# A change to a kernel

A Trainium2 kernel in Tile. Each change is traced through the code before it is run; then its result is given, and at the end why.

## The inputs

From the reference program:

~~~python
D_MODEL = 1024
BATCH = 1
SEQ = 1024
DEPTH = 1
DEC_BATCH = 1
DEC_SEQ = 64
PAST_LEN = 1024
CHUNK = 64
EPS = 1e-6
N_BRANCH = 3
POOL_WINDOWS = (2, 4, 8, 16)
POOL_GROUPS = 4
POOL_GW = D_MODEL // 8
D_A = POOL_GROUPS * POOL_GW
POOL_HIST = 16 - 1
SGU_LEN = 128
SGU_GROUPS = 4
D_B = D_MODEL // 2
SGU_GW = D_B // SGU_GROUPS
GLA_HEADS = 4
GLA_DK = D_MODEL // 2 // GLA_HEADS
GLA_DV = D_MODEL // GLA_HEADS
D_CK = GLA_HEADS * GLA_DK
D_CV = GLA_HEADS * GLA_DV
GLA_RANK = 16
GLA_NORMALIZER = 16.0
GLA_BLOCK = CHUNK // 4
SPLIT_SIZES = (D_A, D_A, D_B, D_B, D_B, D_CK, D_CK, D_CV, D_CV, GLA_RANK, N_BRANCH * D_MODEL)
D_IN = 2 * D_A + 3 * D_B + 2 * D_CK + 2 * D_CV + GLA_RANK + N_BRANCH * D_MODEL
kernel_name = "hybrid_pool_sgu_gla_streaming_step"
_drawn_inputs = setup_inputs
def setup_inputs(seed: int = 0) -> dict:
    key = jax.random.key(seed)
    ks = jax.random.split(key, 26)
    nrm = lambda k, shape, s: jax.random.normal(k, shape, jnp.float32) * s
    D = D_MODEL
    return {
        "x_prompt": nrm(ks[0], (BATCH, SEQ, D), 1.0),
        "x_sample": nrm(ks[1], (DEC_BATCH, DEC_SEQ, D), 1.0),
        "state_pool": nrm(ks[2], (DEPTH, DEC_BATCH, POOL_HIST, D_A), 1.0),
        "state_gla": nrm(ks[3], (DEPTH, DEC_BATCH, GLA_HEADS, GLA_DK, GLA_DV), 1.0),
        "c_prompt": nrm(ks[4], (BATCH, D), 1.0),
        "c_sample": nrm(ks[5], (DEC_BATCH, D), 1.0),
        "ada_w": nrm(ks[6], (DEPTH, D, 3 * D), 0.3 * D ** -0.5),
        "ada_b": nrm(ks[7], (DEPTH, 3 * D), 0.1),
        "pre_norm_g": 1.0 + nrm(ks[8], (DEPTH, D), 0.05),
        "post_norm_g": 1.0 + nrm(ks[9], (DEPTH, D), 0.05),
        "w_in": nrm(ks[10], (DEPTH, D, D_IN), D ** -0.5),
        "pool_w": nrm(ks[11], (DEPTH, POOL_GROUPS, POOL_GW, POOL_GW), POOL_GW ** -0.5),
        "pool_scale": 1.0 + nrm(ks[12], (DEPTH, D_A), 0.1),
        "sgu_norm_g": 1.0 + nrm(ks[13], (DEPTH, D_B), 0.05),
        "sgu_w": nrm(ks[14], (DEPTH, SGU_GROUPS, SGU_LEN, SGU_LEN), SGU_LEN ** -0.5),
        "sgu_b": 1.0 + nrm(ks[15], (DEPTH, SGU_GROUPS, SGU_LEN), 0.1),
        "gla_wa2": nrm(ks[16], (DEPTH, GLA_RANK, D_CK), GLA_RANK ** -0.5),
        "gla_ba": nrm(ks[17], (DEPTH, D_CK), 0.1),
        "gla_norm_g": 1.0 + nrm(ks[18], (DEPTH, GLA_DV), 0.05),
        "w_oa": nrm(ks[19], (DEPTH, D_A, D), D_A ** -0.5),
        "w_ob": nrm(ks[20], (DEPTH, D_B, D), D_B ** -0.5),
        "w_oc": nrm(ks[21], (DEPTH, D_CV, D), D_CV ** -0.5),
        "w_out": nrm(ks[22], (DEPTH, D, D), D ** -0.5),
    }
def setup_inputs(seed=0):
    import zlib
    import numpy as np
    out = dict(_drawn_inputs(seed))
    spreads = {}
    factors = {'state_pool': 5.544,
     'post_norm_g': 5.346,
     'pool_scale': 5.594,
     'sgu_b': 5.31,
     'gla_norm_g': 8.0}
    for name, (base, spread) in spreads.items():
        noise = np.random.default_rng([zlib.crc32(name.encode()), seed]).standard_normal(out[name].shape)
        drawn = base * np.exp(spread * noise) if base else spread * noise
        out[name] = __import__('jax').numpy.asarray(drawn.astype(out[name].dtype))
    for name, factor in factors.items():
        out[name] = (out[name] * factor).astype(out[name].dtype)
    return out
~~~

## The kernel

This version passes the check below. Parts that the changes do not touch are left out, as marked.

~~~python
from contextlib import ExitStack
from itertools import cycle
import concourse.bass as bass
import concourse.tile as tile
from concourse import mybir
from concourse._compat import with_exitstack
F32 = mybir.dt.float32
F32R = mybir.dt.float32r
BF16 = mybir.dt.bfloat16
U8 = mybir.dt.uint8
AF = mybir.ActivationFunctionType
ALU = mybir.AluOpType
AX = mybir.AxisListType
PSUM = bass.MemoryType.PSUM
P = 128
D = 1024
KB = D // P
TH = 512
NS = 64
SH = NS // 2
PC = TH + SH
CH = PC // 2
EPS = 1e-6
HIST = 15
LEVELS = (64, 32, 16, 8, 4, 2, 1)
WINDOWS = (2, 4, 8, 16)
O_A, O_GA, O_U, O_VB, O_GB = 0, 512, 1024, 1536, 2048
O_Q, O_K, O_VC, O_GC, O_ZLR, O_GM = 2560, 3072, 3584, 4608, 5632, 5648
UC = 256
BLK = PC + 16
AHEAD = 400
# ... lines 32 to 42 stand in the diff
    list(range(2, 16)),
    [16, 17, *range(18, 26), *range(42, 46)],
    [*range(26, 34), *range(46, 52)],
# ... lines 46 to 51 stand in the diff
    tc: tile.TileContext,
    x_prompt,
    x_sample,
    state_pool,
    state_gla,
# ... lines 57 to 76 left out
    cst_mask,
# ... lines 78 to 84 left out
):
    nc = tc.nc
    act, dve, pool, pe, sp = nc.scalar, nc.vector, nc.gpsimd, nc.tensor, nc.sync
    adaw, win, woa, wob, woc, wout = ada_w[0], w_in[0], w_oa[0], w_ob[0], w_oc[0], w_out[0]
    cpool = ctx.enter_context(tc.tile_pool(name="cpool", bufs=1))
    mpool = ctx.enter_context(tc.tile_pool(name="mpool", bufs=1))
    bpool = ctx.enter_context(tc.tile_pool(name="bpool", bufs=1))
    dpool = ctx.enter_context(tc.tile_pool(name="dpool", bufs=1, space=bass.MemoryType.DRAM))
    wpool = ctx.enter_context(tc.tile_pool(name="wpool", bufs=1))
    hpool = ctx.enter_context(tc.tile_pool(name="hpool", bufs=1))
    psum = ctx.enter_context(tc.tile_pool(name="psum", bufs=1, space=PSUM))
    first = ExitStack()
    c1pool = first.enter_context(tc.tile_pool(name="c1pool", bufs=1))
    serial = [0]
    cur = {}
    def nm(base):
        serial[0] += 1
        return f"{base}_{serial[0]}"
    def const(shape, dt, name):
        return cpool.tile(shape, dt, name=name, tag=name, bufs=1)
    def const1(shape, dt, name, bufs=1):
        return c1pool.tile(shape, dt, name=nm(name), tag=name, bufs=bufs)
    def dram(shape, name):
        return dpool.tile(shape, F32, name=name, tag=name, bufs=1)
    def stage(name, dt):
        return bpool.tile([P, BLK], dt, name=nm(name), tag="s", bufs=9)
    def blk(name, dt=F32):
        return cur["blk"](name, dt)
# ... lines 113 to 119 stand in the diff
        def take(name, dt=F32R):
            held.append(next(it))
            return make(held[-1], dt)
        take.held = held
        return take
    def ring(places, make=xslot):
        return taker(cycle(places), make)
    cur["blk"] = ring(range(NX))
    latest = {}
    def behind():
        es = ExitStack()
        for i in latest.values():
            es.enter_context(tc.issue_after(i.ins))
        return es
    def ahead():
        return tc.high_priority(AHEAD) if cur["ahead"] else behind()
    roles = {}
    def role(name, dt=F32):
        return roles[name](name, dt)[:, 0:TH]
    def small(n):
        return mpool.tile([P, 8], F32, name=nm("sm"), tag="small", bufs=14)
    def scratch():
        return mpool.tile([P, 512], BF16, name=nm("scr"), tag="scr", bufs=1)
    third = psum.tile([P, 2, 512], F32, name="third", tag="third", bufs=1)
    def apsum():
        return psum.tile([P, 512], F32, name=nm("aps"), tag="aps", bufs=2)
    def spsum():
        return psum.tile([P, 2, 512], F32, name=nm("sps"), tag="sps", bufs=2)
    def halves(ap):
        return ap.rearrange("p (c n) -> p c n", c=2)
    cf = const([P, NCF], F32, "cf")
    one = cf[:, 0:P]
    recip = cf[:, P : P + 64].rearrange("p (g w) -> p g w", g=4)
    ident = cf[:, P + 64 :]
    crows = blk("crows")[:16, 0:P]
    rows = blk("rows")[:46, 0:P]
    cols = const([P, 62], F32, "cols")
    def rows_in(*pairs):
        for dst, src in pairs:
# ... lines 159 to 166 left out
    ccv = const([P, 16], F32, "ccv")
    cc = const([P, KB, 2], F32, "cc")
    mod_a = const([P, KB, 2], F32, "mod_a")
    mod_b = const([P, KB, 2], F32, "mod_b")
# ... lines 171 to 173 left out
    def condition():
        ps = apsum()
# ... lines 176 to 179 left out
        dve.scalar_tensor_tensor(ccv, th_c, 1.0, c, op0=ALU.add, op1=ALU.mult)
        dve.tensor_scalar(
            cc, ccv.rearrange("p (s k) -> p k s", s=2), 0.5, None, op0=ALU.mult
# ... lines 183 to 192 left out
    def columns():
        ps = apsum()
        pe.transpose(ps[:, 0:46], rows, ident[0:46, 0:46])
        dve.tensor_copy(cols[:, 0:46], ps[:, 0:46])
        dve.tensor_scalar(pscale, cols[:, 32:36], 0.5, None, op0=ALU.mult)
        dve.tensor_scalar(glag, cols[:, 36:38], 0.5 * P ** -0.5, None, op0=ALU.mult)
    def rstd_of(dst, ss, n, scale, rowsn=P):
        dve.tensor_scalar(dst[:rowsn, :n], ss, scale, EPS, op0=ALU.mult, op1=ALU.add)
        return pool.tensor_tensor(dst[:rowsn, :n], dst[:rowsn, :n], nhalf[:rowsn, :n], op=ALU.pow)
# ... lines 202 to 207 stand in the diff
    z_gm = [dram([P, 2 * PC], f"z_gm{i}") for i in range(24)]
    z_ya = [dram([P, 2 * PC], f"z_ya{i}") for i in range(4)]
    z_yc = [dram([P, 2 * PC], f"z_yc{i}") for i in range(8)]
    z_gate = [[dram([P, 512], f"z_gate{i}{j}") for j in range(2)] for i in range(2)]
    z_ub = [dram([P, 2 * PC], f"z_ub{i}") for i in range(4)]
    z_m = [dram([P, 2 * PC], f"z_m{i}") for i in range(8)]
    z_yb = [dram([P, 2 * PC], f"z_yb{i}") for i in range(4)]
    later = []
    def put_later(dst, src):
        later.append([LATER, dst, src])
    def tick(steps=1):
        for e in later:
            e[0] -= steps
        while later and later[0][0] <= 0:
            _, dst, src = later.pop(0)
            sp.dma_start(dst, src)
    def store(dst, pc, t):
        put_later(dst[:, pc * PC : (pc + 1) * PC], t)
# ... lines 226 to 230 left out
    def x_load():
        hx = taker(range(18))
        for i in (8, 0, 1, 2, 3, 4, 5, 6, 7):
            m = NS if i == 8 else P
            xt = [hx("x", F32), hx("x", F32)]
            for j in range(2):
                sp.dma_start(xt[j][:m, 0:512], x_src(i)[:, j * 512 : (j + 1) * 512])
            xs.append((xt, m))
    def x_norm(tiles):
        for xt, m in tiles:
            ss = small(2)
# ... lines 242 to 266 left out
        ps = apsum()
# ... lines 268 to 429 left out
    def s_unit(src, c0, Bb, nkk, post, off=0, raw=None, feed=None):
# ... lines 431 to 443 left out
        def step(ps, w, name, kk, first):
            hi, lo = w
            bh, bl = Bb[name][kk]
            kw = {"skip_group_check": not first}
            for c in range(2):
                o = ps[:, c, 0:CH]
                cs = slice(c * CH, (c + 1) * CH)
                pe.matmul(o, hi[:, kk, :], bh[:, cs], start=(first and kk == 0), stop=False, **kw)
                pe.matmul(o, hi[:, kk, :], bl[:, cs], start=False, stop=False, **kw)
            for c in range(2):
                cs = slice(c * CH, (c + 1) * CH)
# ... lines 455 to 475 left out
        p1 = stage("p1", F32)
        act.copy(view(p1), vA)
        yield nkk
        if not feed:
            product(pB, s2, "T2", True)
        u2 = stage("u2", F32)
        dve.tensor_add(view(u2), view(p1), vB)
        yield nkk
        product(pA, A(0, 1), "B21", False)
        c11 = stage("c11", F32)
        act.copy(view(c11), vA)
        post(0, 0, c11)
        yield nkk
        s3 = sf(A(0, 0), A(1, 0), True)
        product(pB, s3, "T3", False)
        u3 = stage("u3", F32)
        dve.tensor_add(view(u3), view(p1), vB)
        yield nkk
        if not feed:
            pC = third
            product(pC, s1, "T1", True)
        vC = pC[:, :, 0:CH]
        dve.tensor_add(view(u3), view(u3), vC)
        yield nkk
# ... lines 500 to 502 left out
        yield nkk
        s4 = sf(A(0, 1), s2, True)
        product(pC, s4, "B22", False)
        dve.tensor_add(view(u2), view(u2), vC)
        post(0, 1, u2)
        post(1, 1, u3)
# ... lines 509 to 526 stand in the diff
        )
        dve.memset(wmT, 0.0)
        ps = apsum()
        wt = blk("sguw")
        sp.dma_start(
            wt[:, 0:512].rearrange("p (g j) -> p g j", g=4), sgu_w[0].rearrange("g i j -> i g j")
# ... lines 533 to 535 left out
        dve.copy_predicated(
            wmT,
            up_m.unsqueeze(1).broadcast_to([P, 4, P]),
            ps.rearrange("p (g i) -> p g i", g=4),
        )
        ht = blk("hist")
        sp.dma_start(ht[:HIST, 0:512], state_pool[0, 0])
        ps = apsum()
        for g in range(4):
            pe.transpose(
                ps[:, g * HIST : (g + 1) * HIST],
                ht[:HIST, g * P : (g + 1) * P],
                ident[:HIST, :HIST],
            )
        dve.tensor_copy(hist_s, ps[:, 0 : 4 * HIST].rearrange("p (g t) -> p g t", g=4))
    def decay_in():
        wa2 = late("wa2", F32R)[0:96, :]
        w3 = blk("w3")
        for i in range(6):
            sp.dma_start(w3[16 * i : 16 * i + 16, 0:512], gla_wa2[0])
        wz = blk("wz")[:, 0:P].rearrange("p (k n) -> p k n", k=KB)
        sp.dma_start(wz, win[:, O_ZLR : O_ZLR + 16].rearrange("(k p) n -> p k n", p=P))
# ... lines 558 to 564 stand in the diff
    def decay(wa2, wzs):
        acc = []
        for terms in ((("B11", 0),), (("B21", 1),), (("T1", 0), ("B22", 1))):
            ps = third if len(acc) == 2 else spsum()
            n = 0
            for name, odd in terms:
                for kk in range(4):
                    for part in Hb[name][kk]:
                        for c in range(2):
                            pe.matmul(
                                ps[0:32, c, 0:CH],
                                wzs[:, 2 * kk + odd, :],
                                part[:, c * CH : (c + 1) * CH],
# ... lines 578 to 581 left out
            acc.append(ps[0:32, :, 0:CH])
        d = blk("zd")[0:32, 0:PC]
        act.copy(halves(d), acc[0])
        z3 = []
        for p in range(2):
            z = blk("z")[0:32, 0:PC]
            dve.tensor_add(halves(z), halves(d), acc[1 + p])
            zz = (late("z3", F32R)[0:96, :], const1([96, SH], F32R, "z3s", 2))
# ... lines 590 to 594 left out
        yield 7.0
        def soft(items):
            ats = []
            for src, dst, bias in items:
                n = dst.shape[1]
# ... lines 600 to 603 left out
            for at in ats:
                last = act.activation(at, at, AF.Exp, scale=-1.0)
# ... lines 606 to 608 left out
            for at, (src, dst, bias) in zip(ats, items):
                dve.tensor_sub(dst, dst, at)
        for pair in range(2):
            items, las = [], []
            for head in (2 * pair, 2 * pair + 1):
                for p in range(2):
# ... lines 615 to 619 left out
                    la = blk("la")[:, 0:TH]
                    items.append((ps, la, ba_col[:, head : head + 1]))
                    las.append((head, p, la))
            soft(items)
            for head, p, la in las:
                bc = blk("bc")[:, 0:TH]
                for c in range(4):
                    cs = slice(c * P, (c + 1) * P)
                    dve.tensor_tensor_scan(
                        bc[:, cs], one, la[:, cs], 0.0, op0=ALU.mult, op1=ALU.add
                    )
                put_later(z_bc[head][:, p * TH : (p + 1) * TH], bc)
            yield 6.0
        ps = apsum()
        items = []
        las = blk("las")[:, 0 : 4 * NS]
        for head in range(4):
            for p in range(2):
                pe.matmul(
                    ps[:, head * NS + p * SH : head * NS + (p + 1) * SH],
                    wa2[:, head * P : (head + 1) * P],
                    z3[p][1],
                    start=True,
                    stop=True,
                )
# ... lines 645 to 655 stand in the diff
    def keep(dst):
        def post(i, p, t):
            store(dst[i], p, t[:, 0:PC])
        return post
    def post_v(head):
        def post(i, p, t):
# ... lines 662 to 664 left out
            vt = blk("vt")
            act.copy(vt[:, 0:512], ps)
            put_later(
                z_v[head][p][:, :, i * P : (i + 1) * P],
                vt[:, 0:512].rearrange("p (c d) -> p c d", c=4),
# ... lines 670 to 676 stand in the diff
    def silu2(t):
        th = blk("th")[:, 0:PC]
        act.activation(th, t, AF.Tanh, scale=0.5)
        dve.scalar_tensor_tensor(t, th, 1.0, t, op0=ALU.add, op1=ALU.mult)
    def post_gc(head):
        def post(i, p, t):
            silu2(t[:, 0:PC])
            store(z_gc[2 * head + i], p, t[:, 0:PC])
        return post
    def post_gm(b0):
        def post(i, p, t):
            act.activation(t[:, 0:PC], t[:, 0:PC], AF.Tanh, scale=0.5)
            store(z_gm[b0 + i], p, t[:, 0:PC])
        return post
    st = {}
    def run_sum(e, n, w):
        cur_, step, base = e, 1, 0
        while step < w:
            nx = blk("run")
            dve.tensor_add(
                nx[:, base + step : n], cur_[:, base + step : n], cur_[:, base : n - step]
            )
            cur_, base, step = nx, base + step, step * 2
        return cur_
# ... lines 701 to 707 stand in the diff
        def mean_minus(d, s, e, n, w):
            dve.scalar_tensor_tensor(
                d, s[:, HIST : HIST + n], 1.0 / w, e[:, HIST : HIST + n],
                op0=ALU.mult, op1=ALU.subtract,
            )
        def post(i, p, t):
# ... lines 714 to 716 left out
            if es is None:
                es = st["es", g] = const1([P, HIST + NS], F32, "es", 2)
                dve.tensor_copy(es[:, 0:HIST], hist_s[:, g, :])
            dve.tensor_copy(
                es[:, HIST + p * SH : HIST + (p + 1) * SH], t[:, HIST + TH : HIST + PC]
            )
            if p == 0:
                dve.memset(t[:, 0:HIST], 0.0)
                tail = st["tail", g] = const1([P, HIST], F32, "tail", 2)
                dve.tensor_copy(tail, t[:, TH : TH + HIST])
            else:
                dve.tensor_copy(t[:, 0:HIST], st.pop(("tail", g)))
                hist_out(new_pool_prompt, g, t[:, TH : TH + HIST])
            s = run_sum(t, HIST + TH, w)
            d = blk("d")
            mean_minus(d[:, 0:TH], s, t, TH, w)
            if p == 0:
                dve.tensor_mul(d[:, 0:16], s[:, HIST : HIST + 16], recip[:, g, :])
                dve.tensor_sub(d[:, 0:16], d[:, 0:16], t[:, HIST : HIST + 16])
# ... lines 736 to 739 left out
            if p == 1:
                st.pop(("es", g))
                hist_out(new_pool_sample, g, es[:, NS : NS + HIST])
# ... lines 743 to 755 left out
    def post_ga(unit):
        def post(i, p, t):
# ... lines 758 to 761 left out
            store(z_ya[g], p, t[:, 0:PC])
        return post
    def post_vb(unit):
        def post(i, p, t):
            g = 2 * unit + i
            gs = slice(g * P, (g + 1) * P)
            if not vtok:
                vtok.extend(xslot(i)[:, 0:512] for i in range(8))
                vtok.append(late("vtoks")[:NS, :])
            ps = apsum()
            for c in range(4):
                cs = slice(c * P, (c + 1) * P)
                pe.transpose(ps[:, cs], t[:, cs], ident)
            for c in range(4):
                cs = slice(c * P, (c + 1) * P)
                if c % 2:
                    dve.tensor_copy(vtok[4 * p + c][:, gs], ps[:, cs])
                else:
                    act.copy(vtok[4 * p + c][:, gs], ps[:, cs])
            ps = apsum()
            pe.transpose(ps[:SH, 0:P], t[:, TH:PC], ident)
            act.copy(vtok[8][p * SH : (p + 1) * SH, gs], ps[:SH, 0:P])
        return post
    vtok = []
    def layer_norm(v, m):
        s6 = small(6)
        dve.bn_stats(s6[:m, 0:6], v)
        mv = small(2)
        dve.bn_aggr(mv[:m, 0:2], s6[:m, 0:6])
        r = small(1)
        rstd_of(r, mv[:m, 1:2], 1, 1.0, m)
# ... lines 793 to 799 stand in the diff
        pool.tensor_mul(gv, vtok[8], gv)
        put_later(new_sgu_v_sample[0, 0], gv)
        ps = apsum()
        for g in range(4):
            pe.matmul(
# ... lines 805 to 810 left out
        for g in range(4):
            dve.scalar_tensor_tensor(
                ss[:, g, :],
# ... lines 814 to 816 left out
                op0=ALU.mult,
                op1=ALU.add,
            )
        yield 3.0
        for p in range(2):
            for c in range(4):
                layer_norm(vtok[4 * p + c], P)
                yield 1.0
            for g in range(4):
# ... lines 826 to 835 left out
                dve.scalar_tensor_tensor(
# ... lines 837 to 841 left out
                    op1=ALU.add,
                )
                dve.tensor_copy(t[:, TH:PC], ss[:, g, p * SH : (p + 1) * SH])
                y = load(z_ub[g], p * PC, PC, "ub", stage)
                pool.tensor_mul(t[:, 0:PC], t[:, 0:PC], y[:, 0:PC])
                store(z_yb[g], p, t[:, 0:PC])
                yield 1.5
# ... lines 849 to 852 left out
    def post_gb(unit):
        def post(i, p, t):
# ... lines 855 to 858 left out
            dve.scalar_tensor_tensor(t, t, 0.5, u[:, 0:PC], op0=ALU.mult, op1=ALU.mult)
            store(z_ub[g], p, t)
        return post
    def load(src, c0, n, name, alloc=None):
        t = (alloc or blk)(name, F32)
        sp.dma_start(t[:, 0:n], src[:, c0 : c0 + n])
        return t
    def level_factors(X, q, k, bc, W, s):
        def v(t):
            return t[:, :W].rearrange("p (b two s) -> p b two s", two=2, s=s)
        bv, xv, kv, qv = v(bc), v(X), v(k), v(q)
        ref = bv[:, :, 0, s - 1 : s].broadcast_to([P, W // (2 * s), s])
        dve.tensor_sub(xv[:, :, 1, :], bv[:, :, 1, :], ref)
        if s > 1:
            dve.tensor_sub(xv[:, :, 0, :], ref, bv[:, :, 0, :])
            act.activation(X[:, :W], X[:, :W], AF.Exp, scale=1.0 / 16)
            pool.tensor_mul(xv[:, :, 0, :], xv[:, :, 0, :], kv[:, :, 0, :])
        else:
# ... lines 877 to 882 stand in the diff
        E = small(nch)
        act.activation(E[:, 0:nch], bv[:, :, L - 1], AF.Exp, scale=1.0 / 16)
        kd, qd = role("kd"), role("qd")
        dve.tensor_sub(
            kd[:, :W].rearrange("p (c t) -> p c t", t=L),
            bv[:, :, L - 1 : L].broadcast_to([P, nch, L]),
            bv,
        )
        act.activation(kd[:, :W], kd[:, :W], AF.Exp, scale=1.0 / 16)
        pool.tensor_mul(kd[:, :W], kd[:, :W], k[:, :W])
        act.activation(qd[:, :W], bc[:, :W], AF.Exp, scale=1.0 / 16)
        pool.tensor_mul(qd[:, :W], qd[:, :W], q[:, :W])
        return E, kd, qd
    def snew():
        st["S"] = 1 - st.get("S", 1)
        return mpool.tile([P, 256], F32, name=nm("S"), tag=f"S{st['S']}", bufs=1)
    def rload(name, src, c0):
        return load(src, c0, TH, name, lambda name, dt: role(name))
    def gla(head, h):
        q = rload("q", z_q[head], h * PC)
        k = rload("k", z_k[head], h * PC)
        bc = rload("bc", z_bc[head], h * TH)
        v = []
        for j in range(2):
            t = role("v").rearrange("p (c d) -> p c d", c=2)
            sp.dma_start(t, z_v[head][h][:, 2 * j : 2 * j + 2, :])
            v += [t[:, 0, :], t[:, 1, :]]
        E, kd, qd = decayed(q, k, bc, TH, P)
        att = role("att").rearrange("p (c i) -> p c i", c=4)
        pool.memset(att, 0.0)
        yield 2.0
        ps = apsum()
        for c in range(4):
            pe.transpose(ps[:, c * P : (c + 1) * P], kd[:, c * P : (c + 1) * P], ident)
        ktok = role("ktok")
        act.copy(ktok, ps)
        for li, s in enumerate(LEVELS[:-1]):
            X = role("X")
            level_factors(X, q, k, bc, TH, s)
            ps = apsum()
            for c in range(4):
                xc = X[:, c * P : (c + 1) * P]
# ... lines 925 to 933 left out
            if s >= 32:
                for b in range(64 // s):
                    l, r = 2 * s * b, 2 * s * b + s
                    dve.tensor_copy(
                        att[l : l + s, :, r : r + s],
                        ps[l : l + s, :].rearrange("p (c i) -> p c i", c=4)[:, :, 0:s],
# ... lines 940 to 948 stand in the diff
        odd = role("X")[:, 0:256].rearrange("p (c b) -> p c b", c=4)
        dve.tensor_sub(odd, bv[:, :, :, 1], bv[:, :, :, 0])
        act.activation(odd, odd, AF.Exp, scale=1.0 / 16)
        dve.tensor_mul(odd, odd, q.rearrange("p (c b two) -> p c b two", c=4, two=2)[:, :, :, 1])
        for c2 in range(2):
            ps = apsum()[:, 0:384].rearrange("p (c n) -> p c n", c=2)
            for c in range(2):
                cs = slice((2 * c2 + c) * P, (2 * c2 + c + 1) * P)
                pe.matmul(ps[:, c, 0:P], k[:, cs], q[:, cs], start=True, stop=True)
                pe.matmul(ps[:, c, P:], k[:, cs], odd[:, 2 * c2 + c, :], start=True, stop=True)
            av = att[:, 2 * c2 : 2 * c2 + 2, :]
# ... lines 960 to 966 stand in the diff
        osb = [role("osb"), role("osb")]
        ss = small(4)
        state = st["state"] if h == 1 else None
        for c in range(4):
            ps = apsum()
            o, kv = ps[:, 0:256], ps[:, 256:512]
            cs = slice(c * P, (c + 1) * P)
            pe.matmul(kv, ktok[:, cs], v[c], start=True, stop=True)
            pe.matmul(o, att[:, c, :], v[c], start=True, stop=state is None)
            if state is not None:
                pe.matmul(o, qd[:, cs], state, start=False, stop=True)
# ... lines 978 to 980 left out
            else:
                dve.scalar_tensor_tensor(
                    new, state, E[:, c : c + 1], kv, op0=ALU.mult, op1=ALU.add
                )
            state = new
            act.activation(scratch()[:, 0:256], o, AF.Square, accum_out=ss[:, c : c + 1])
            act.copy(osb[c // 2][:, (c % 2) * 256 : (c % 2 + 1) * 256], o)
            yield 1.2
        st["state"] = state
        if h == 1:
            put_later(new_gla_prompt[0, 0, head], state)
        r = small(4)
        rstd_of(r, ss[:, 0:4], 4, 1.0 / (256 * P))
        for c in range(4):
            o = osb[c // 2][:, (c % 2) * 256 : (c % 2 + 1) * 256]
            act.activation(o, o, AF.Copy, scale=r[:, c : c + 1])
        for b in range(2):
            g = rload("gc", z_gc[2 * head + b], h * PC)
            ps = apsum()
            for c in range(4):
                o = osb[c // 2][:, (c % 2) * 256 + b * P : (c % 2) * 256 + (b + 1) * P]
                pe.transpose(ps[:, c * P : (c + 1) * P], o, ident)
            dve.scalar_tensor_tensor(g, ps, glag[:, b : b + 1], g, op0=ALU.mult, op1=ALU.mult)
            put_later(z_yc[2 * head + b][:, h * PC : h * PC + TH], g)
            yield 1.0
    def gla_sample():
        W = 4 * NS
        q, k = role("q"), role("k")
        for z, t in ((z_q, q), (z_k, k)):
            for head in range(4):
                sp.dma_start(
                    t[:, head * NS : (head + 1) * NS].rearrange("p (a n) -> p a n", a=2),
                    z[head].rearrange("p (a n) -> p a n", a=2)[:, :, TH:PC],
                )
        v = []
        for j in range(2):
            t = role("v").rearrange("p (c d) -> p c d", c=2)
# ... lines 1018 to 1024 stand in the diff
        ps = apsum()
        for c in range(4):
            pe.transpose(ps[:NS, c * P : (c + 1) * P], kd[:, c * NS : (c + 1) * NS], ident)
        ktok = role("ktok")
        act.copy(ktok[:NS, 0:512], ps[:NS, :])
        s0s = []
        for c in range(4):
            if c % 2 == 0:
                pair = role("s0")
            s0 = pair[:, (c % 2) * 256 : (c % 2 + 1) * 256]
            sp.dma_start(s0, state_gla[0, 0, c])
            s0s.append(s0)
# ... lines 1037 to 1041 left out
            dve.scalar_tensor_tensor(
                new, s0, E[:, c : c + 1], ps[:, 0:256], op0=ALU.mult, op1=ALU.add
            )
            put_later(new_gla_sample[0, 0, c], new)
            yield 1.0
        for li, s in enumerate(LEVELS):
            if s == 64:
                continue
            X = role("X")
            level_factors(X, q, k, bc, W, s)
            ps = apsum()
            for c in range(4):
                xc = X[:, c * NS : (c + 1) * NS]
# ... lines 1055 to 1063 stand in the diff
            )
            yield 1.2
        ps = apsum()
        for c in range(4):
            cs = slice(c * NS, (c + 1) * NS)
            pe.matmul(ps[:NS, cs], k[:, cs], q[:, cs], start=True, stop=True)
        dve.copy_predicated(
            att,
            eye_m[:NS, 0:NS].unsqueeze(1).broadcast_to([NS, 4, NS]),
            ps[:NS, 0:W].rearrange("p (c i) -> p c i", c=4),
        )
        osb = [role("osb"), role("osb")]
        ss = small(4)
        for c in range(4):
            ps = apsum()
            pe.matmul(ps[:NS, 0:256], att[:, c, :], v[c], start=True, stop=False)
# ... lines 1080 to 1082 left out
            act.activation(
                scratch()[:NS, 0:256], ps[:NS, 0:256], AF.Square, accum_out=ss[:NS, c : c + 1]
            )
            dve.tensor_copy(osb[c // 2][:NS, (c % 2) * 256 : (c % 2 + 1) * 256], ps[:NS, 0:256])
        r = small(4)
        rstd_of(r, ss[:NS, 0:4], 4, 1.0 / (256 * P), NS)
        ps = apsum()
        for c in range(4):
            for b in range(2):
                j = 2 * c + b
                o = osb[c // 2][:NS, (c % 2) * 256 + b * P : (c % 2) * 256 + (b + 1) * P]
                dve.tensor_scalar(o, o, r[:NS, c : c + 1], None, op0=ALU.mult)
                pe.transpose(ps[:, j * NS : (j + 1) * NS], o, ident[:NS, :NS])
        g = role("gc").rearrange("p (j n) -> p j n", j=8)
# ... lines 1097 to 1109 left out
    def pair_in(z, p, alloc, raw_alloc):
        t = load(z, p * PC, PC, "raw", raw_alloc)[:, 0:PC]
        hl = (alloc("hi", F32R), alloc("lo", F32R))
        turn[0] += 1
        split(t, hl, act, pool if turn[0] % 3 == 0 else dve)
        return hl
    def blocks_in(z, dst, spots):
        for j, where in spots:
            t = [
                [load(z[2 * j + i], p * PC, PC, "y", blk)[:, 0:PC] for p in range(2)]
                for i in range(2)
            ]
            strassen_b(dst, j, t[0], t[1], taker(where))
            yield 1.0
    def w_unit(src, c0, nk, alloc=None):
        out = []
        for k0 in range(0, nk, 4):
            r = wpool.tile([P, 4, UC], F32, name=nm("raw"), tag="wraw", bufs=NRAW)
            sp.dma_start(
                r, src[k0 * P : (k0 + 4) * P, c0 : c0 + UC].rearrange("(k p) n -> p k n", p=P)
            )
            for j in range(2):
                if alloc and (j + k0 // 4) % 2:
                    hi, lo = alloc("hi", F32R)[:, 0:512], alloc("lo", F32R)[:, 0:512]
                else:
                    hi, lo = whl("hi", "whi"), whl("lo", "wlo")
                hi, lo = (x.rearrange("p (k c) -> p k c", c=UC) for x in (hi, lo))
                s = r[:, 2 * j : 2 * j + 2, :]
                turn[0] += 1
                with ahead():
                    act.copy(hi, s)
                    (pool if turn[0] % 2 == 0 else dve).tensor_sub(lo, s, hi.bitcast(F32))
                out += [(hi[:, i, :], lo[:, i, :]) for i in range(2)]
        return out
    mp = {}
    def m_pair(k, p, t=None):
        alloc = taker(m_places[4 * ((k + 2) % KB) + 2 * p :])
        if t is None:
            hl = pair_in(z_m[k], p, alloc, blk)
        else:
            hl = (alloc("hi"), alloc("lo"))
            split(t, hl, act, dve)
        mp[k, p] = hl
        for j in range(2):
            pool.tensor_copy(
                ms[j][:, k, p * SH : (p + 1) * SH], hl[j][:, TH:PC].bitcast(F32)
            )
    def post_m(br, u):
        def post(i, p, t):
            j, t = 2 * u + i, t[:, 0:PC]
            th = load(z_gm[br * 8 + j], p * PC, PC, "gm", blk)[:, 0:PC]
# ... lines 1161 to 1173 stand in the diff
                m_pair(k, p)
                yield 1.0
    def out_phase():
        gate = {}
        for s in range(2):
            for j in range(2):
                gate[s, j] = stage("gate", F32)
                sp.dma_start(gate[s, j][:, 0:512], z_gate[s][j])
        take = taker(m_places[32:])
        ob = [[take("ob", F32), take("ob", F32)] for _ in range(9)]
        ss = [small(4) for _ in range(9)]
        def finish(i, n):
            r = small(1)
            dve.tensor_reduce(r[:n, 0:1], ss[i][:n, 0:4], axis=AX.X, op=ALU.add)
            rstd_of(r, r[:n, 0:1], 1, 0.25 / D, n)
            for j in range(2):
                xt = stage("xr", F32)
                sp.dma_start(xt[:n, 0:512], x_src(i)[:, j * 512 : (j + 1) * 512])
                o = ob[i][j][:n, 0:512]
                dve.scalar_tensor_tensor(
                    o, o, r[:n, 0:1], xt[:n, 0:512], op0=ALU.mult, op1=ALU.add
                )
                sp.dma_start(y_dst(i)[:, j * 512 : (j + 1) * 512], o)
        for u in range(4):
            w = w_unit(wout, u * UC, KB, blk)
            for i in range(9):
                n = NS if i == 8 else P
                ps = (third[:, i // 2 % 2, :] if i % 2 else spsum()[:, 0, :])[:n, 0:UC]
                for k in range(KB):
                    if i == 8:
                        mh, ml = ms[0][:, k, :], ms[1][:, k, :]
                    else:
                        cs = slice((i % 4) * P, (i % 4 + 1) * P)
                        mh, ml = (x[:, cs] for x in mp[k, i // 4])
                    wh, wl = w[k]
# ... lines 1209 to 1214 left out
                cs = slice((u % 2) * UC, (u % 2 + 1) * UC)
# ... lines 1216 to 1220 left out
    def run(*gens):
        for g in gens:
            for _ in g:
                tick()
# ... lines 1225 to 1227 left out
    def weave(main, side, ratio):
        credit = 0.0
        for c in main:
            tick()
            credit += c * ratio
            while credit > 0:
                try:
                    credit -= next(side)
                    tick()
                except StopIteration:
                    credit = -1e9
        run(side)
    with first:
# ... lines 1241 to 1256 left out
        with behind():
            columns()
            wa2, wzs = next(din)
# ... lines 1260 to 1275 left out
        vs = [win_unit(O_VC + head * 256, post_v(head)) for head in range(4)]
        gcs = [win_unit(O_GC + head * 256, post_gc(head)) for head in range(4)]
        gm = [win_unit(O_GM + j * 256, post_gm(2 * j)) for j in range(12)]
# ... lines 1279 to 1310 left out
        def last_units():
            for g in gm[3:]:
                for i, c in enumerate(g):
                    yield c
                    if i % 2 == 0:
                        next(gate_steps, None)
        def last_heads():
            yield from gla(2, 1)
            yield from gla(3, 0)
            yield from gla(3, 1)
            roles["X"] = ring([8, 9])
            yield from gla_sample()
        weave(last_units(), last_heads(), R3)
        run(gate_steps)
        tick(LATER)
    def in_order():
        out = [i for n in PRODUCTS for i in places[n]]
        for n in PRODUCTS:
            places[n].clear()
        return out
    def operand():
        return {n: [None] * 4 for n in PRODUCTS}
    def fed(j):
        pass
    cur["blk"] = ring(range(NX))
    free = in_order()
    Ab, Bb, Cb = operand(), operand(), operand()
    run(blocks_in(z_ya, Ab, ((0, free[0:14]), (1, free[14:28]))))
    a_free = in_order()
    def units(w, blocks, nkk, br):
        for u in range(4):
            if br == 2 and u == 3:
                for j in range(2):
                    ms.append(stage("ms", F32R)[:, 0:512].rearrange("p (k n) -> p k n", k=KB))
# ... lines 1345 to 1363 stand in the diff
    run(out_phase())
    tick(LATER)
_INS = [
    "x_prompt", "x_sample", "state_pool", "state_gla", "c_prompt", "c_sample", "ada_w", "ada_b",
    "pre_norm_g", "post_norm_g", "w_in", "pool_w", "pool_scale", "sgu_norm_g", "sgu_w", "sgu_b",
# ... lines 1369 to 1373 left out
]
def _constants():
    import numpy as np
    f = np.ones((P, NCF), np.float32)
    for g, w in enumerate(WINDOWS):
# ... lines 1379 to 1393 stand in the diff
    import concourse.bacc as _bacc
    import concourse.tile as _tile
    from concourse import mybir as _mybir
    from concourse.bass_utils import run_bass_kernel_spmd as _run
    nc = _bacc.Bacc("TRN2", target_bir_lowering=False, num_devices=1)
# ... lines 1399 to 1401 left out
    given += [("cst_f32", cf), ("cst_mask", cu)]
# ... lines 1403 to 1417 left out
~~~

## The check

Each version is built for the chip and then run in the instruction-level simulator with its race detector on. The run must end, and the outputs must be finite and agree with the reference within bounds. A version can fail by a data race, a semaphore race, a deadlock, NaN or inf, wrong values, a read of memory that it has not written, or a refusal by the build. The simulator fills memory that was never written with NaN and refuses most reads of bytes that still belong to an earlier tile. Tile gives a tile its slot at its first write; tiles of one tag take their slots in the order in which the code first writes them, while other ready work may be reordered; a deadlock over slots is found when the kernel is built. The race detector takes semaphore waits and drains, with what follows from them, as order. Queue order serves between TensorE's matmuls and transposes, except in the row-tile case below; on another engine it does not order a compute instruction's write after an earlier compute instruction's read, whatever the distance. It also counts as data races, when nothing orders them, two engines on one PSUM bank and 32-partition quadrant, reads included; two matmuls from different row tiles of one tiling mode into one bank and quadrant; and two Pool instructions in which different Q7 cores both read or both write the same 16 partitions, the cores being counted from each operand's start partition. A wait on an engine's compute instruction covers its earlier compute instructions. Most reads of SBUF or PSUM bytes last written under another tensor's name are refused, padding included.

## Change 1, to the kernel above

~~~diff
--- before.py
+++ after.py
@@ -32,11 +32,11 @@
 LATER = 1
 NH = 56
 NX = 12
-NRAW, NW = 2, 2
+NRAW, NW = 2, 3
 R1 = R2 = R3 = 0.41
 ROLES = {
     "q": [0], "k": [1], "bc": [2], "v": [3, 4], "ktok": [5], "qd": [6], "att": [7],
-    "X": [8, 9, 11], "osb": [8, 9], "kd": [10], "gc": [10], "s0": [2, 11],
+    "X": [8, 9, 11], "osb": [8, 9], "kd": [10], "gc": [10, 5], "s0": [2, 11],
 }
 PRODUCTS = ("B11", "T2", "B21", "T3", "T1", "T4", "B22")
 H_PLACES = (
@@ -46,6 +46,7 @@
     [*range(34, 42), *range(52, 56), 0, 1],
 )
 NCF = P + 64 + P
+NCM = 7 * 64 + 2 * P
 @with_exitstack
 def tile_hybrid_pool_sgu_gla_step(
     ctx: ExitStack,
@@ -113,7 +114,7 @@
     def xslot(i, dt=F32):
         return bpool.tile([P, PC], dt, name=nm("x"), tag=f"x{i}", bufs=1)
     def slot(i, dt=F32):
-        return hpool.tile([P, PC], dt, name=nm("h"), tag=f"h{i}", bufs=1)
+        return (hpool if i < NH else cur["more"]).tile([P, PC], dt, name=nm("h"), tag=f"h{i}", bufs=1)
     def taker(places, make=slot):
         it = iter(places)
         held = []
@@ -202,6 +203,7 @@
     z_q = [dram([P, 2 * PC], f"z_q{i}") for i in range(4)]
     z_k = [dram([P, 2 * PC], f"z_k{i}") for i in range(4)]
     z_bc = [dram([P, 2 * TH], f"z_bc{i}") for i in range(4)]
+    z_bcs = dram([P, 4 * NS], "z_bcs")
     z_v = [[dram([P, 4, 256], f"z_v{i}_{j}") for j in range(2)] for i in range(4)]
     z_vs = [dram([NS, 256], f"z_vs{i}") for i in range(4)]
     z_gc = [dram([P, 2 * PC], f"z_gc{i}") for i in range(8)]
@@ -509,18 +511,18 @@
         yield nkk
     lc = {}
     hist_s = const1([P, 4, HIST], F32, "hist_s")
-    bc_s = const([P, 4, NS], F32, "bc_s")
-    cm = const([P, 7 * 256 + 2 * P], U8, "cm")
-    eye_m = cm[:, 1792 : 1792 + P]
-    up_m = cm[:, 1792 + P : 1792 + 2 * P]
+    cm = const([P, NCM], U8, "cm")
+    eye_m = cm[:, 448 : 448 + P]
+    up_m = cm[:, 448 + P : 448 + 2 * P]
     def late_consts():
         plw = lc["plw"] = late("plw").rearrange("p (g d) -> p g d", g=4)
         sgub = lc["sgub"] = late("sgub")
         wmT = lc["wmT"] = late("wmT").rearrange("p (g i) -> p g i", g=4)
-        for i in range(4):
-            mt = blk("mask")
-            sp.dma_start(mt[:, 0:512], cst_mask[:, i * 512 : (i + 1) * 512])
-            pool.tensor_copy(cm[:, i * 512 : (i + 1) * 512], mt[:, 0:512])
+        for i in range(2):
+            mt = blk("mask")[:, 0 : NCM // 2]
+            ms_ = slice(i * NCM // 2, (i + 1) * NCM // 2)
+            sp.dma_start(mt, cst_mask[:, ms_])
+            pool.tensor_copy(cm[:, ms_], mt)
         sp.dma_start(plw, pool_w[0].rearrange("g c d -> c g d"))
         sp.dma_start(
             sgub, sgu_b[0].rearrange("g i -> (g i)").unsqueeze(0).broadcast_to([P, 512])
@@ -558,7 +560,7 @@
         yield
         act.copy(wa2, w3[0:96, 0:512])
         dve.tensor_sub(wa2[64:96, :], w3[64:96, 0:512], wa2[64:96, :].bitcast(F32))
-        wzs = const1([P, KB, 32], F32R, "wzs")
+        wzs = const1([P, KB, 32], F32R, "once")
         act.copy(wzs[:, :, 0:16], wz)
         dve.tensor_sub(wzs[:, :, 16:32], wz, wzs[:, :, 0:16].bitcast(F32))
         yield wa2, wzs
@@ -645,11 +647,13 @@
             hs = slice(head * NS, (head + 1) * NS)
             items.append((ps[:, hs], las[:, hs], ba_col[:, head : head + 1]))
         soft(items)
+        bc = blk("bc")[:, 0 : 4 * NS]
         for h in range(4):
             dve.tensor_tensor_scan(
-                bc_s[:, h, :], one[:, 0:NS], las[:, h * NS : (h + 1) * NS], 0.0,
+                bc[:, h * NS : (h + 1) * NS], one[:, 0:NS], las[:, h * NS : (h + 1) * NS], 0.0,
                 op0=ALU.mult, op1=ALU.add,
             )
+        put_later(z_bcs, bc)
         yield 2.0
     def win_unit(c0, post, off=0):
         return s_unit(win, c0, Hb, 4, post, off)
@@ -670,7 +674,7 @@
             )
             ps = apsum()
             pe.transpose(ps[:SH, 0:P], t[:, TH:PC], ident)
-            vs = const1([SH, P], F32, "vs", 2)
+            vs = const1([SH, P], F32, "row", 2)
             act.copy(vs, ps[:SH, 0:P])
             put_later(z_vs[head][p * SH : (p + 1) * SH, i * P : (i + 1) * P], vs)
         return post
@@ -701,7 +705,7 @@
     def hist_out(dst, g, src):
         ps = apsum()
         pe.transpose(ps[:HIST, 0:P], src, ident)
-        ho = const1([HIST, P], F32, "ho", 2)
+        ho = const1([SH, P], F32, "row", 2)[:HIST, :]
         act.copy(ho, ps[:HIST, 0:P])
         put_later(dst[0, 0, :, g * P : (g + 1) * P], ho)
     def post_a(unit):
@@ -793,7 +797,7 @@
         dve.tensor_scalar(v, v, mv[:m, 0:1], r[:m, 0:1], op0=ALU.subtract, op1=ALU.mult)
     def sgu():
         sgub, wmT = lc["sgub"], lc["wmT"]
-        ss = const1([P, 4, NS], F32, "ssv")
+        ss = const1([P, 4, NS], F32, "once")
         layer_norm(vtok[8], NS)
         gv = late("gv")[:NS, :]
         sp.dma_start(gv, sgu_norm_g[0:1, :].broadcast_to([NS, 512]))
@@ -877,6 +881,9 @@
             act.activation(xv[:, :, 1, :], xv[:, :, 1, :], AF.Exp, scale=1.0 / 16)
             pool.tensor_copy(xv[:, :, 0, :], kv[:, :, 0, :])
         dve.tensor_mul(xv[:, :, 1, :], xv[:, :, 1, :], qv[:, :, 1, :])
+    def level_mask(li, s, L):
+        m = cm[:L, li * 64 : li * 64 + L // 2].rearrange("p (b s) -> p b s", s=s)
+        return m.unsqueeze(1).broadcast_to([L, 4, L // (2 * s), s])
     def decayed(q, k, bc, W, L):
         nch = W // L
         bv = bc[:, :W].rearrange("p (c t) -> p c t", t=L)
@@ -940,9 +947,9 @@
                     )
             else:
                 dve.copy_predicated(
-                    att.rearrange("p c (b two s) -> p (c b) two s", two=2, s=s)[:, :, 1, :],
-                    cm[:, li * 256 : (li + 1) * 256].rearrange("p (b s) -> p b s", s=s),
-                    ps.rearrange("p (b two s) -> p b two s", two=2, s=s)[:, :, 1, :],
+                    att.rearrange("p c (b two s) -> p c b two s", two=2, s=s)[:, :, :, 1, :],
+                    level_mask(li, s, P),
+                    ps.rearrange("p (c b two s) -> p c b two s", c=4, two=2, s=s)[:, :, :, 1, :],
                 )
             yield 2.0
         bv = bc.rearrange("p (c b two) -> p c b two", c=4, two=2)
@@ -960,7 +967,7 @@
             dve.copy_predicated(av, eye_m.unsqueeze(1).broadcast_to([P, 2, P]), ps[:, :, 0:P])
             dve.copy_predicated(
                 av.rearrange("p c (b two) -> p c b two", two=2)[:, :, :, 1],
-                cm[:, 6 * 256 : 6 * 256 + P].rearrange("p (c b) -> p c b", c=2),
+                cm[:, 6 * 64 : 7 * 64].unsqueeze(1).broadcast_to([P, 2, 64]),
                 ps[:, :, P:],
             )
         yield 2.0
@@ -1018,7 +1025,8 @@
             for c in range(2):
                 sp.dma_start(t[:NS, c, :], z_vs[2 * j + c])
             v += [t[:NS, 0, :], t[:NS, 1, :]]
-        bc = bc_s.rearrange("p h t -> p (h t)")
+        bc = q[:, W : 2 * W]
+        sp.dma_start(bc, z_bcs)
         att = role("att")[:NS, 0 : 4 * NS].rearrange("p (c i) -> p c i", c=4)
         pool.memset(att, 0.0)
         E, kd, qd = decayed(q, k, bc, W, NS)
@@ -1055,9 +1063,7 @@
                 pe.matmul(ps[:NS, c * NS : (c + 1) * NS], xc, xc, start=True, stop=True)
             dve.copy_predicated(
                 att.rearrange("p c (b two s) -> p c b two s", two=2, s=s)[:, :, :, 1, :],
-                cm[:NS, li * 256 : (li + 1) * 256]
-                .rearrange("p (c x) -> p c x", c=4)[:, :, 0:SH]
-                .rearrange("p c (b s) -> p c b s", s=s),
+                level_mask(li, s, NS),
                 ps[:NS, 0:W].rearrange("p (c b two s) -> p c b two s", c=4, two=2, s=s)[
                     :, :, :, 1, :
                 ],
@@ -1161,13 +1167,49 @@
             dve.scalar_tensor_tensor(t, th, 1.0, t, op0=ALU.add, op1=ALU.mult)
             if br:
                 m = load(z_m[j], p * PC, PC, "m", blk)[:, 0:PC]
-                pool.tensor_add(t, t, m)
+                dve.tensor_add(t, t, m)
             if br < 2 or u < 3:
                 store(z_m[j], p, t)
             else:
                 m_pair(j, p, t)
         return post
-    ms = []
+    Bp = {}
+    def pairs_in(z, dst, places_):
+        alloc = taker(places_)
+        for k in range(4):
+            for p in range(2):
+                dst[k, p] = pair_in(z[k], p, alloc, blk)
+                yield 1.0
+    def plain_units(w, src):
+        n = 0
+        for u in range(4):
+            with ahead():
+                wk = w_unit(w, u * UC, 4)
+            for i in range(2):
+                j = 2 * u + i
+                for p in range(2):
+                    ps = third if n % 3 == 2 else spsum()
+                    n += 1
+                    for k in range(4):
+                        wh, wl = (x[:, i * P : (i + 1) * P] for x in wk[k])
+                        bh, bl = src[k, p]
+                        for c in range(2):
+                            o, cs = ps[:, c, 0:CH], slice(c * CH, (c + 1) * CH)
+                            pe.matmul(o, wh, bh[:, cs], start=(k == 0), stop=False)
+                            pe.matmul(o, wh, bl[:, cs], start=False, stop=False)
+                        for c in range(2):
+                            o, cs = ps[:, c, 0:CH], slice(c * CH, (c + 1) * CH)
+                            pe.matmul(o, wl, bh[:, cs], start=False, stop=(k == 3))
+                    th = load(z_gm[8 + j], p * PC, PC, "gm", blk)[:, 0:PC]
+                    t = stage("t", F32)[:, 0:PC]
+                    dve.scalar_tensor_tensor(
+                        halves(t), halves(th), 1.0, ps[:, :, 0:CH], op0=ALU.add, op1=ALU.mult
+                    )
+                    m = load(z_m[j], p * PC, PC, "m", blk)[:, 0:PC]
+                    pool.tensor_add(t, t, m)
+                    store(z_m[j], p, t)
+                    yield 2.0
+    ms, m_places = [], []
     def out_in():
         for k in range(6):
             for p in range(2):
@@ -1345,19 +1387,24 @@
             yield from s_unit(
                 w, u * UC, blocks, nkk, post_m(br, u), feed=None if u else fed
             )
+    cur["more"] = ctx.enter_context(tc.tile_pool(name="more", bufs=1))
+    rest = [*free[28:56], *range(NH, NH + 5)]
     weave(
         units(woa, Ab, 2, 0),
-        blocks_in(z_yb, Bb, ((0, free[28:42]), (1, free[42:56]))),
+        pairs_in(z_yb, Bp, rest[0:16]),
+        0.2,
+    )
+    rest = [*rest[16:], *a_free]
+    weave(
+        plain_units(wob, Bp),
+        blocks_in(z_yc, Cb, ((j, rest[14 * j : 14 * j + 14]) for j in range(3))),
         0.1,
     )
-    b_free = in_order()
-    weave(
-        units(wob, Bb, 2, 1),
-        blocks_in(z_yc, Cb, ((0, a_free[0:14]), (1, a_free[14:28]))),
-        0.1,
-    )
-    run(blocks_in(z_yc, Cb, ((2, b_free[0:14]), (3, b_free[14:28]))))
-    m_places = in_order()
+    last = blocks_in(z_yc, Cb, ((3, free[28:42]),))
+    def fed(j):
+        if j == 0:
+            run(last)
+            m_places.extend(in_order())
     run(units(woc, Cb, 4, 2))
     tick(LATER)
     run(out_in())
@@ -1379,15 +1426,15 @@
         for t in range(16):
             f[:, P + g * 16 + t] = np.float32(1.0) / np.float32(min(w, t + 1))
     f[:, P + 64 :] = np.eye(P, dtype=np.float32)
-    u = np.zeros((P, 7 * 256 + 2 * P), np.float32)
+    u = np.zeros((P, NCM), np.float32)
     j = np.arange(P)[:, None]
     i = np.arange(P)[None, :]
     for li, s in enumerate(LEVELS):
         ok = (j // (2 * s) == i // (2 * s)) & (j % (2 * s) < s) & (i % (2 * s) >= s)
         right = ok[:, (np.arange(P) % (2 * s)) >= s]
-        u[:, li * 256 : (li + 1) * 256] = np.tile(right, (1, 4))
-    u[:, 1792 : 1792 + P] = j == i
-    u[:, 1792 + P :] = j <= i
+        u[:, li * 64 : (li + 1) * 64] = right
+    u[:, 448 : 448 + P] = j == i
+    u[:, 448 + P :] = j <= i
     return f, u
 def kernel(**inputs):
     import numpy as _np
~~~

### Trace

1. Hunks in order. NW 2→3; role "gc" becomes [10, 5]; NCM = 7*64+2*128 = 704. `slot` sends i ≥ 56 to pool "more". New DRAM z_bcs [P,256]. cm shrinks to [P,704], bc_s goes. Mask load: two halves. wzs and ssv share tag "once"; vs and ho share "row". Decay scans go to a blk tile, then z_bcs. `level_mask` replaces two mask views; a third, the s=1 view in gla, becomes cm[:, 6*64 : 7*64]. The sample pass reloads bc into q[:, 256:512]. post_m adds on DVE. New `pairs_in`, `plain_units`; branch 1 no longer uses `s_unit`. New place lists `rest`, `last`, a second `fed`. The host mask table shrinks.

2. Mask load. `slice(i * NCM // 2, (i + 1) * NCM // 2)` gives 0:352 and 352:704, and a blk tile holds 544 columns. Host side `right` has 64 columns for every s, so li*64 fits; li=6 ends at 448, eye is 448:576, up is 576:704. Both eye_m and up_m match `u[:, 448 : 448 + P]` and what follows. The DRAM declaration is left out; it is fed by `("cst_mask", cu)`.

3. `level_mask(li, s, P)`: for s=16, cm[:, 192:256] as (b=4, s=16), broadcast to [128,4,4,16]. att gives c=4, b=128/32=4, s=16; ps the same. For s=2: b=32, [128,4,32,2] on all three. The old table was `np.tile(right, (1, 4))`, so a zero step over c reads equal values. Sample, s=32: cm[:64, 64:96], b=1, [64,4,1,32]; s=1: cm[:64, 384:416], b=32. The first 32 columns of `right` belong to i < 64, the same as the old 0:SH cut. Does a pattern with three free dims pass? The old sample call already carried c (step 64), b, s over 32 of 64 columns, which does not merge, so the form is not new in rank; a zero step mask was in use with up_m. The diagonal case: cm[:, 384:448] broadcast to [P,2,64] against ps[:, :, P:], also [P,2,64].

4. Sample bc. Writer: four scans fill blk columns 0:256, then `put_later(z_bcs, bc)` before `yield 2.0`, so a tick emits the store. Reader: `sp.dma_start(bc, z_bcs)` in gla_sample, traced after head 3. z_bcs is a DRAM tile like the other z_ tensors, so the dependency is tracked. q is 512 wide; the four head loads fill 0:256 and bc fills 256:512. Does any code read q past 256? `decayed` and `level_factors` cut at :W = 256, and q[:, cs] ends at 256. Order in memory is (h t) on both sides. Values agree.

5. Role "gc". Head trace: b=0 takes 10, b=1 takes 5. Slot 5 held ktok, whose last reader is the kv matmul of c=3, traced before the gc load. The next head's ktok comes after `put_later(... g)` and a yield. Eight head halves make 16 takes, so gla_sample takes 10 again, after its kd there has been read by the transposes. No wait points forward.

6. "row": vs writes 32 partitions and is read whole; ho writes and reads 15. No stale partition is read. hist_out already asked for four tiles out of two between ticks; the stores depend only on their own copies, which precede them, so a third copy waits on a DMA that waits on nothing newer. "once": wzs is last read by the matmuls at the start of decay, ssv is first written in sgu, which needs all vb units; all four g slices are written before use. The driver lines are left out, but nothing printed re-reads wzs later.

7. Places. free has 56 entries (4 blocks × 14). Ab takes free[0:28]. rest = 28 + 5 = 33. `pairs_in` takes 4·2·2 = 16, exactly rest[0:16] = free[28:44]. Then rest = 17 + 28 = 45, and C blocks 0..2 take 42: free[44:56], 56..60, a_free[0:25]. Block 3 takes free[28:42]. All 56 are distinct, and none of blocks 0..2 meets Bp's free[28:44] while plain_units runs. a_free is rewritten only after units(woa) is traced. The lazy generator reads `rest` after its last rebinding.

8. `fed`. units looks up `fed` when it runs, so woa sees the empty one and woc the new one. fed(0) runs `last`, whose 14 slots were Bp's, all readers traced. Then m_places gets 56 entries in PRODUCTS order as before. Where `s_unit` calls feed is left out; block 3 (kk=3) is needed only by steps for kk=3 if feed goes by index, and fed(0) builds it at the first call. m_places is next read at u=3 through m_pair, then in out_in and out_phase, by which time it is full. The nested `run` ticks from inside a generator; tick pops before issuing the DMA, so no entry goes out twice.

9. plain_units. Weights: w_unit(wob, u*256, 4) yields k=0..3, two whi and two wlo tiles; with three buffers the next unit's second tile waits on this unit's matmuls, which are traced earlier and need no later tile. Trip u=0,i=0,p=0: spsum; then spsum, third, spsum... Each c is its own bank, 272 ≤ 512 columns. Per bank: start at k=0 with wh·bh, then wh·bl, wl·bh, through k=3, stop at the last. The Trainium skill's PSUM page states that a start clears the whole bank's bits on the 32-partition quadrants that the matmul writes; only one group lives in each bank, so no partial sum is lost. `third` is reread by DVE then rewritten by PE, both tracked on one tile. Operand names: bh [P,544] float32r, wh[:, i*128:(i+1)*128]; written by split and w_unit.

10. Epilogue: (th+1)·ps with th from z_gm[8+j], as post_m(1,·) did; one PSUM input. m comes from z_m[j], stored by branch 0; its final stores are put before the `yield nkk` that ends s_unit, so they are emitted. The sum runs on Pool over SBUF tiles only, legal. store precedes `yield 2.0`, so branch 2 reads the new value. The last trip j=7, p=1 is flushed likewise. halves splits at 272, the layout the stores use.

11. `with ahead()` around w_unit nests another ahead. With cur["ahead"] set that only raises priority; otherwise it adds edges to earlier instructions. Neither makes a cycle.

12. Space. c1pool closes before "more" opens; more is 5·2176 = 10880 bytes. NW adds 4 KiB if whi and wlo each have NW buffers, against 2368 bytes freed in cpool. The total cannot be formed: late and whl are left out.

13. Weighing: arithmetic, shapes and orders close. The riskiest new access is C block 3 being written over Bp's slots from within fed(0), closed by `last` being run only under units(woc), after plain_units has traced every read of Bp. What remains is space and the unseen feed call. The forecast is a pass.

Verdict before the run: it passes the check (chance of passing: 78 in 100).

### Result

The version passed the check.

## Why change 1 passed

A near version deadlocked:

~~~text
DeadlockException: Deadlock detected!
Tile x_1761_10514 (needed by I-10515, InstDMACopy from kernel.py::1043) is waiting for a slot of tag 'x2' of pool 'bpool' (bufs=1); all of that tag's slots are held by x_1754_10494.
Tile x_1876_11377 (needed by I-11378, InstDMACopy from kernel.py::868) is waiting for a slot of tag 'x0' of pool 'bpool' (bufs=1); all of that tag's slots are held by x_1750_10478.
Tile x_1877_11379 (needed by I-11380, InstDMACopy from kernel.py::868) is waiting for a slot of tag 'x1' of pool 'bpool' (bufs=1); all of that tag's slots are held by x_1751_10479.
[cut]
~~~

From that version to this one (the hunks that bear on the fault; 4 others are left out):

~~~diff
--- before.py
+++ after.py
@@ -37,5 +37,5 @@
 ROLES = {
     "q": [0], "k": [1], "bc": [2], "v": [3, 4], "ktok": [5], "qd": [6], "att": [7],
-    "X": [8, 9, 11], "osb": [8, 9], "kd": [10], "gc": [10], "s0": [2, 11],
+    "X": [8, 9, 11], "osb": [8, 9], "kd": [10], "gc": [10, 5], "s0": [2, 11],
 }
 PRODUCTS = ("B11", "T2", "B21", "T3", "T1", "T4", "B22")
@@ -1026,6 +1026,6 @@
                 sp.dma_start(t[:NS, c, :], z_vs[2 * j + c])
             v += [t[:NS, 0, :], t[:NS, 1, :]]
-        bc = role("bc")
-        sp.dma_start(bc[:, 0:W], z_bcs)
+        bc = q[:, W : 2 * W]
+        sp.dma_start(bc, z_bcs)
         att = role("att")[:NS, 0 : 4 * NS].rearrange("p (c i) -> p c i", c=4)
         pool.memset(att, 0.0)
~~~

The fragile place is the buffer for the decay sums in `gla_sample`. The maps `"bc": [2]` and `"s0": [2, 11]` share x2, and the first `role("s0")` takes it. The sums are still needed afterwards, because `level_factors(X, q, k, bc, W, s)` reads them after the s0 loop.

The near version had `bc = role("bc")`. Counting the serial numbers in code order from q gives q 1750, k 1751, v 1752 and 1753, bc 1754, att 1755, E 1756, kd 1757, qd 1758, the transpose `ps` 1759, ktok 1760 and s0 1761. The message says exactly this: x_1761 waits for x2, held by x_1754. Its x0 and x1 lines are q and k, also still needed by the level loop, with later loads queued behind them.

How the wait closes is likely this: the s0 updates keep the two `aps` slots and the level products need them, while bc is freed only after the levels.

Here `bc = q[:, W : 2 * W]` puts the sums in columns 256 to 511 of q's x0 tile, whose sample data fills 0 to 255. So x2 is free when s0 asks. Before the change, `bc_s` was a constant outside these slots. The rule is the code's slot map plus its one-buffer tags, as the message reports.

On a chip. No chip run of this version is shown, and a pass in the simulator leaves that open.

The trace in hindsight. The forecast was right, but step 4 checked values, writer and column ranges of the new bc. The trace did not compare its slot with `"s0": [2, 11]`, the risk that the near version shows.

Recounted: 28 + 5 = 33 places, 17 + 28 = 45 in the second `rest`, 42 taken; 5·2176 = 10880 bytes; 1024 + 1344 = 2368 bytes. One detail of step 3 is false: it gives `cm[:, 192:256]` for s=16, but `LEVELS` puts 16 at li=2, so `li * 64` gives columns 128:192, and 192:256 is the mask of s=8. The shapes and the conclusion of that step stand.

Step 8 rested on the left-out feed call, step 11 on the unprinted value of `cur["ahead"]`, and step 12 on an unseen space total. The pass settles all three for this version, as it does the deadlock doubts of steps 5 and 6. Step 13 ranked the C block over Bp as riskiest; no run shown broke there.

To carry over. When a constant becomes a tile from a role map with one buffer per slot, list every later role that takes the same slot, and check that the new tile's last read is traced before that take.
